# A change to a kernel

A Trainium2 kernel in raw Bass. Each change is traced through the code before it is run; then its result is given, and at the end why.

## The inputs

From the reference program:

~~~python
D_MODEL = 1024
BATCH = 1
SEQ = 512
DEPTH = 2
MLA_HEADS = 4
MLA_Q_LORA = 384
MLA_KV_LORA = 256
MLA_NOPE_DIM = 128
MLA_ROPE_DIM = 64
MLA_V_DIM = 128
MLA_WIDTH = MLA_HEADS * MLA_V_DIM
ROPE_THETA = 10000.0
Q_BLOCK = 128
MLSTM_HEADS = 4
MLSTM_HEAD_DIM = 64
MLSTM_WIDTH = MLSTM_HEADS * MLSTM_HEAD_DIM
MLSTM_CONV = 5
MLSTM_CHUNK = 64
FNET_GROUPS = 4
FNET_GROUP_DIM = 64
FNET_WIDTH = FNET_GROUPS * FNET_GROUP_DIM
MIX_WIDTH = MLA_WIDTH + MLSTM_WIDTH + FNET_WIDTH
IN_SPLITS = (MLA_Q_LORA, MLA_KV_LORA, MLA_ROPE_DIM, MLSTM_WIDTH, MLSTM_WIDTH, MLSTM_WIDTH, 4 * MLSTM_HEADS, FNET_WIDTH)
D_IN = MLA_Q_LORA + MLA_KV_LORA + MLA_ROPE_DIM + 3 * MLSTM_WIDTH + 4 * MLSTM_HEADS + FNET_WIDTH
D_FF = 2816
PLE_DIM = 256
EPS = 1e-6
HEAD_DIM = 64
A_Q_HEADS = 8
A_KV_HEADS = 2
WINDOW = 128
ROPE_DIM = HEAD_DIM // 4
ROPE_THETA_2 = 500000.0
B_HEADS = 4
B_DK = 64
B_DV = 64
C_HEADS = 4
C_DK = 64
C_DV = 64
CONV_WIDTH = 4
CHUNK = 64
C_CONV_CH = C_HEADS * (2 * C_DK + C_DV)
def setup_inputs(seed=0):
    out = dict(first_inputs(seed))
    for name, value in second_inputs(seed + 1).items():
        if name != "x":
            out[name + "_2"] = value
    return out
def setup_inputs(seed=0):
    import zlib
    import numpy as np
    out = dict(_drawn_inputs(seed))
    spreads = {}
    factors = {'ffn1_norm': 4.462,
     'mix_norm': 2.796,
     'mla_q_norm': 8.0,
     'mla_kv_norm': 8.0,
     'mlstm_conv_b': 2.794,
     'mlstm_i_bias': 8.0,
     'mlstm_head_norm': 8.0,
     'mlstm_skip': 8.0,
     'fnet_b': 3.896,
     'ffn2_norm': 5.568,
     'ple_gate_norm': 8.0,
     'ple_post_norm': 4.555,
     'norm_mix_2': 2.685,
     'attn_q_norm_2': 8.0,
     'attn_k_norm_2': 8.0,
     'attn_sinks_2': 200.0,
     'hgrn_out_norm_2': 7.925,
     'gdn_a_log_2': 3.366,
     'gdn_out_norm_2': 7.901,
     'norm_ffn_2': 5.479}
    for name, (base, spread) in spreads.items():
        noise = np.random.default_rng([zlib.crc32(name.encode()), seed]).standard_normal(out[name].shape)
        drawn = base * np.exp(spread * noise) if base else spread * noise
        out[name] = __import__('jax').numpy.asarray(drawn.astype(out[name].dtype))
    for name, factor in factors.items():
        out[name] = (out[name] * factor).astype(out[name].dtype)
    return out
~~~

## The kernel

This version passes the check below. Parts that the changes do not touch are left out, as marked.

~~~python
import math
from contextlib import ExitStack
import numpy as np
import concourse.bass as bass
from concourse import mybir
F32 = mybir.dt.float32
F32R = mybir.dt.float32r
I32 = mybir.dt.int32
ALU = mybir.AluOpType
ACT = mybir.ActivationFunctionType
AX = mybir.AxisListType
P = 128
S = 512
ST = S // P
# ... lines 15 to 19 left out
HD = 64
# ... lines 21 to 85 left out
def pack(columns):
    where, at = {}, 0
# ... lines 88 to 93 left out
    for names in (BLOCK1, BLOCK2):
        at = common
# ... lines 96 to 100 left out
    for name, a in columns.items():
        dst, base = (second, common) if name in BLOCK2 else (first, 0)
        at = where[name][0] - base
# ... lines 104 to 110 left out
def columns_of(table):
    at, out = 0, {}
# ... lines 113 to 120 left out
def program(nc, t, where, ctx):
    def sb(name, shape, dt=F32):
        return ctx.enter_context(nc.sbuf_tensor(name, shape, dt))
# ... lines 124 to 143 left out
    ps = [ctx.enter_context(nc.psum_tensor(f"ps{i}", [P, S], F32)) for i in range(8)]
    V, A, T, G = nc.vector, nc.scalar, nc.tensor, nc.gpsimd
# ... lines 146 to 160 left out
    class Stage:
        last = None
        count = 0
# ... lines 164 to 167 left out
        def sem(self, name):
            if name not in self.sems:
                self.sems[name] = self.held.enter_context(nc.semaphore(f"{name}_{Stage.count}"))
            return self.sems[name]
# ... lines 172 to 194 left out
    class Order:
        def __init__(self, eng, sem):
            self.eng, self.sem, self.count = eng, sem, 0
# ... lines 198 to 201 left out
        def done(self, ins):
            self.tick(ins)
            self.eng.wait_ge(self.sem, self.count)
# ... lines 205 to 219 left out
    def C(name, rows=None, a=0, b=None):
        at, width, r = where[name]
# ... lines 222 to 228 left out
    def col(l, table, name, k=0, rows=P):
        at, width = table[name]
# ... lines 231 to 238 left out
    def split_products(bank, lhs_hi, lhs_lo, rhs_hi, rhs_lo, kt, before=None, first=True, last=True):
# ... lines 240 to 247 left out
        def __init__(self, name, at, kt=DT):
            self.hi = aliased(name + "_hi", [P, kt, S], at)
            self.lo = aliased(name + "_lo", [P, kt, S], at + kt * S)
    class Ring:
        def __init__(self, items):
# ... lines 253 to 256 left out
            self.high_done, self.low_done, self.used = [ctx.enter_context(nc.semaphore(s)) for s in
# ... lines 258 to 266 left out
        def clear(self, sp):
            for sem in self.landed + [self.high_done, self.low_done, self.used]:
# ... lines 269 to 279 left out
        def high(self, act, n):
# ... lines 281 to 286 left out
            if n >= HL:
                act.wait_ge(self.used, n - HL + 1)
            A.activation(self.hi[:, n % HL, 0:size], raw[:, n % RAW, 0:size], ACT.Copy).then_inc(self.high_done, 1)
# ... lines 290 to 355 left out
    class Emit:
# ... lines 357 to 359 left out
        def act(self, act, k):
            if self.dst:
                A.activation(self.dst.hi[:, k, :], h[:, k, :], ACT.Copy, scale=self.gains[k]).then_inc(self.high, 1)
# ... lines 363 to 383 left out
    class ShiftEmit(Emit):
        def __init__(self, st, tag, gains, shifts, dst, whole):
            super().__init__(st, tag, gains, dst)
            self.shifts, self.whole = shifts, whole
            self.sums, self.rooted, self.scaled = [st.sem(tag + n) for n in ("_sums", "_rooted", "_scaled")]
# ... lines 389 to 395 left out
        def pe(self, pe):
            self.summed(pe)
            T.matmul(ps[6][:, :], ones(P), hsq[:, :], start=True, stop=True).then_inc(self.sums, 1)
        def act_finish(self, act):
            act.wait_ge(self.sums, 1)
            A.activation(root, ps[6][:, :], ACT.Sqrt, scale=1.0 / D, bias=self.bias()).then_inc(self.rooted, 1)
            for k in range(DT):
                act.wait_ge(self.scaled, k + 1)
                A.activation(self.dst.hi[:, k, :], self.whole[:, k, :], ACT.Copy).then_inc(self.high, 1)
# ... lines 405 to 414 left out
    class Rstd:
        def __init__(self, st, tag, source):
            self.source = source
            self.shifted = isinstance(source, ShiftEmit)
            self.sums, self.rooted, self.inverted = [st.sem(tag + n) for n in ("_sums", "_rooted", "_inverted")]
        def pe(self, pe, consts=None):
            if consts:
                pe.wait_ge(consts, 16)
            if not self.shifted:
                self.source.summed(pe)
                T.matmul(ps[6][:, :], ones(P), hsq[:, :], start=True, stop=True).then_inc(self.sums, 1)
        def act(self, act):
            if not self.shifted:
                act.wait_ge(self.sums, 1)
                A.activation(root, ps[6][:, :], ACT.Sqrt, scale=1.0 / D, bias=C("eps")).then_inc(self.rooted, 1)
        def dve(self, dve):
            if not self.shifted:
                dve.wait_ge(self.rooted, 1)
            V.reciprocal(R[:, :], root).then_inc(self.inverted, 1)
            dve.wait_ge(self.inverted, 1)
    class Norm:
        def __init__(self, st, name, src, dst, gains, width, space, bank, lhs=None):
# ... lines 437 to 448 left out
            self.inverted = st.sem(name + "_inverted")
# ... lines 450 to 480 left out
        def invert(self, dve):
            dve.wait_ge(self.rooted, 1)
            V.reciprocal(self.rstd, self.root).then_inc(self.inverted, 1)
        def dve_finish(self, dve):
            dve.wait_ge(self.inverted, 1)
# ... lines 486 to 521 left out
    class Tables:
# ... lines 523 to 528 left out
        def act_condition(self, act):
            at = cg["cond"][0]
            A.activation(parg[:, at:at + DT], parg[:, at:at + DT], ACT.Silu).then_inc(self.cond_ready, 1)
# ... lines 532 to 584 left out
    class Adaptive:
        def __init__(self, st, l, half):
            self.l, self.half = l, half
            self.landed, self.scaled, self.added, self.used, self.summed = [
                st.sem(f"a{l}{half}_{n}") for n in ("landed", "scaled", "added", "used", "summed")]
        def sp(self, sp, n):
            if n:
                sp.wait_ge(self.used, n)
            sp.dma_start(aw.rearrange("p a n -> p (a n)"), t["ada"][self.l, n + NADA * self.half, :, :]).then_inc(self.landed, 16)
        def pool(self, pool):
            for n in range(NADA):
# ... lines 596 to 610 left out
                pool.sem_inc(self.used, 1)
# ... lines 612 to 619 left out
    class Embed:
        def __init__(self, st, l):
            self.l = l
            self.done, self.copied, self.squares, self.added = [st.sem("e_" + n) for n in ("done", "copied", "squares", "added")]
            self.sums, self.rooted, self.inverted = [st.sem("e_" + n) for n in ("sums", "rooted", "inverted")]
        def pe(self, pe, n):
            ring.ready(pe, n)
            for j in range(DT):
# ... lines 628 to 633 left out
                split_products(ps[4 + j % 2][:, :], w_(ring.hi), w_(ring.lo), p_[0], p_[1], 2) \
                    .then_inc(self.done if j < DT - 1 else ring.used, 1 if j < DT - 1 else 3)
        def pe_sum(self, pe):
            pe.wait_ge(self.added, DT)
            T.matmul(ps[7][:, :], ones(P), e_sum, start=True, stop=True).then_inc(self.sums, 1)
        def act(self, act, n):
            for j in range(DT):
                if j < DT - 1:
                    act.wait_ge(self.done, j + 1)
                else:
                    act.wait_ge(ring.used, n + 3)
                A.activation(e_at[:, j, :], ps[4 + j % 2][:, :], ACT.Copy).then_inc(self.copied, 1)
# ... lines 646 to 649 left out
        def act_root(self, act):
            act.wait_ge(self.sums, 1)
            A.activation(e_rstd, ps[7][:, :], ACT.Sqrt, scale=1.0 / D, bias=C("eps")).then_inc(self.rooted, 1)
# ... lines 653 to 660 left out
        def dve_invert(self, dve):
            dve.wait_ge(self.rooted, 1)
            V.reciprocal(e_rstd, e_rstd).then_inc(self.inverted, 1)
            dve.wait_ge(self.inverted, 1)
# ... lines 665 to 667 left out
    class FeedForward:
        def __init__(self, st, tag, x, hid, source, emit, scales, adaptive=None, embed=None, tables=None, consts=None, store=False):
# ... lines 670 to 689 left out
        def pe(self, pe):
            n = self.n0
            for c, (t0, nt) in enumerate(CHUNKS):
                for j in range(t0, t0 + nt):
                    for a in range(2):
# ... lines 695 to 697 left out
                        split_products(ps[2 * (j % 2) + a][:, :], ring.tile(ring.hi, n), ring.tile(ring.lo, n),
                                       lambda k: self.x.hi[:, k, :], lambda k: self.x.lo[:, k, :], DT,
                                       self.source.tile_wait(pe) if n == self.n0 else None).then_inc(ring.used, 1)
# ... lines 701 to 708 left out
                for o in range(DT):
# ... lines 710 to 714 left out
                    split_products(ps[4 + o % 2][:, :], ring.tile(ring.hi, n), ring.tile(ring.lo, n),
                                   lambda k: self.hid.hi[:, k, :], lambda k: self.hid.lo[:, k, :], nt,
                                   (lambda k: pe.wait_ge(self.hid_ready, t0 + k + 1)) if o == 0 else None).then_inc(ring.used, 1)
# ... lines 718 to 755 left out
        def dve(self, dve):
            n = self.n0
            for c, (t0, nt) in enumerate(CHUNKS):
                for j in range(t0, t0 + nt):
# ... lines 760 to 762 left out
                    dve.wait_ge(ring.used, n + 1)
# ... lines 764 to 766 left out
                    dve.wait_ge(ring.used, n + 2)
# ... lines 768 to 790 left out
                for o in range(DT):
                    dve.wait_ge(ring.used, n + 1)
# ... lines 793 to 856 left out
    class ProjectOut:
        AHEAD = 4
        BANKS = (4, 5, 2, 3, 4, 5, 4, 5)
        def __init__(self, st, emit, late, gates=None):
# ... lines 861 to 875 left out
        def pe(self, pe):
# ... lines 877 to 882 left out
            for j in range(self.AHEAD):
                self.part(pe, j, self.late.tiles, False, True).then_inc(ring.used, 1)
            for j in range(self.AHEAD, DT):
                ring.ready(pe, self.n0 + j)
                pe.wait_ge(self.h_updated, j - 3 if j < 6 else j - 1)
                self.part(pe, j, self.order, True, True).then_inc(ring.used, 1)
            if isinstance(self.emit, ShiftEmit):
                self.emit.pe(pe)
        def act_high(self, act, i):
            A.activation(ys.hi[:, self.order[i], :], yv[:, self.order[i], :], ACT.Copy).then_inc(self.high, 1)
# ... lines 893 to 918 left out
        def dve(self, dve):
# ... lines 920 to 931 left out
            for j in range(DT):
                dve.wait_ge(ring.used, self.n0 + j + 1)
# ... lines 934 to 940 left out
    class GateEmbed:
# ... lines 942 to 949 left out
        def pe(self, pe):
            for j in range(DT):
# ... lines 952 to 957 left out
                split_products(ps[4 + j % 2][:, :], ring.tile(ring.hi, n), ring.tile(ring.lo, n),
                               lambda k: self.x.hi[:, k, :], lambda k: self.x.lo[:, k, :], DT,
                               self.source.tile_wait(pe) if j == 0 else None).then_inc(ring.used, 1)
# ... lines 961 to 975 left out
        def dve(self, dve):
            for j in range(DT):
# ... lines 978 to 980 left out
                dve.wait_ge(ring.used, self.n0 + j + 1)
# ... lines 982 to 991 left out
    class FinalShift(ShiftEmit):
# ... lines 993 to 1005 left out
        def act(self, act, k):
            if k == 0:
                act.wait_ge(self.weights, 2)
            A.activation(sq[:, k % 2, :], h[:, k, :], ACT.Square, scale=final_w[:, k:k + 1]).then_inc(self.squares, 1)
# ... lines 1010 to 1014 left out
    class FinalNorm:
# ... lines 1016 to 1018 left out
        def act(self, act, j):
# ... lines 1020 to 1026 left out
            if j == 9:
                act.wait_ge(self.summed, 1)
                A.activation(rope_tmp, ps[5][:, :], ACT.Sqrt, scale=1.0 / D, bias=C("eps")).then_inc(self.rooted, 1)
        def dve(self, dve, j):
# ... lines 1031 to 1038 left out
            if j == 10:
                dve.wait_ge(self.rooted, 1)
                V.reciprocal(rope_tmp, rope_tmp).then_inc(self.inverted, 1)
# ... lines 1042 to 1045 left out
        def pool(self, pool):
            pool.wait_ge(self.inverted, 1)
# ... lines 1048 to 1063 left out
    class Project:
# ... lines 1065 to 1071 left out
        def pe(self, pe):
            for j in range(self.count):
# ... lines 1074 to 1077 left out
                split_products(ps[j % 4][:, :], ring.tile(ring.hi, n), ring.tile(ring.lo, n),
                               lambda k: self.x.hi[:, k, :], lambda k: self.x.lo[:, k, :], DT,
                               self.source.tile_wait(pe) if j == 0 else None).then_inc(ring.used, 1)
# ... lines 1081 to 1089 left out
            for i in range(4):
# ... lines 1091 to 1097 left out
                mm.then_inc(ring.used, 1)
# ... lines 1099 to 1108 left out
        def dve_rows(self, dve):
            dve.wait_ge(self.row_rooted, 1)
            V.reciprocal(rowsum[:, 1, :], rowsum[:, 0, :]).then_inc(self.rows_inverted, 1)
        def act_rows(self, act, parts):
            act.wait_ge(self.rows_inverted, 1)
            act.wait_ge(ring.used, self.n0 + self.count + 4)
# ... lines 1115 to 1117 left out
        def dve_finish(self, dve, parts):
            dve.wait_ge(self.rows_inverted, 1)
            dve.wait_ge(ring.used, self.n0 + self.count + 4)
# ... lines 1121 to 1123 left out
    class Project1(Project):
        def __init__(self, st, l, m, x, source, space):
# ... lines 1126 to 1132 left out
            vz = m[8]
# ... lines 1134 to 1137 left out
        def sp(self, sp):
            y, cq, ckv, kr, mx, mo, gi, gf, vz, uq, ukv = self.m
# ... lines 1140 to 1154 left out
        def act(self, act):
            y, cq, ckv, kr, mx, mo, gi, gf, vz, uq, ukv = self.m
# ... lines 1157 to 1176 left out
        def dve(self, dve):
            y, cq, ckv, kr, mx, mo, gi, gf, vz, uq, ukv = self.m
            dst = [cq[:, 0, :], cq[:, 1, :], cq[:, 2, :], ckv[:, 0, :], ckv[:, 1, :], mx[:, 0, 2:2 + S], mx[:, 1, 2:2 + S],
                   mo[:, 0, :], mo[:, 1, :], kr, kr_tmp]
            for j in range(self.count):
# ... lines 1182 to 1188 left out
                dve.wait_ge(ring.used, self.n0 + j + 1)
# ... lines 1190 to 1207 left out
    def mixer1_buffers():
# ... lines 1209 to 1212 left out
        vz = m.get(ST, 640)
# ... lines 1214 to 1236 left out
    def mixer1_attention(l, m, work):
        y, cq, ckv, kr, mx, mo, gi, gf, vz, uq, ukv = m
# ... lines 1239 to 1249 left out
        with Stage() as st:
            done, copied = st.sem("done"), st.sem("copied")
            turned, rotated = st.sem("turned"), st.sem("rotated")
            scores_ready, negmax_ready, exp_ready = st.sem("scores_ready"), st.sem("negmax_ready"), st.sem("exp_ready")
            probs_ready, pT_ready, pT_copied = st.sem("probs_ready"), st.sem("pT_ready"), st.sem("pT_copied")
# ... lines 1255 to 1262 left out
            def _(pe):
                for j in range(14):
                    if j >= 4:
                        pe.wait_ge(copied, j - 3)
                    bank = ps[j % 4][:, :]
# ... lines 1268 to 1288 left out
                for m in range(N + 3):
# ... lines 1290 to 1298 left out
                    if 2 <= m < N + 2:
                        g = m - 2
                        pe.wait_ge(probs_ready, g + 1)
# ... lines 1302 to 1316 left out
            def _(act):
                for j in range(14):
                    if j == 2:
                        act.wait_ge(gate_in, 1)
                        A.activation(soft[0:36, :], absf[0:36, :], ACT.Exp, scale=-1.0).then_inc(gate_out, 1)
                        act.wait_ge(gate_out, 1)
                        A.activation(soft[0:36, :], soft[0:36, :], ACT.Ln, bias=C("one", 36)).then_inc(gate_out, 1)
                    if j == 10:
                        act.wait_ge(gate_in, 2)
                        A.activation(M[0:36, :], M[0:36, :], ACT.Exp, scale=-1.0).then_inc(gate_out, 1)
# ... lines 1327 to 1333 left out
                    A.activation(dst, ps[j % 4][:, :], ACT.Copy).then_inc(copied, 1)
# ... lines 1335 to 1340 left out
                for m in range(N):
# ... lines 1342 to 1346 left out
                    if m % ST == 3 and m >= ST:
                        hd = m // ST - 1
                        act.wait_ge(y_ready, hd + 1)
                        A.activation(y[:, hd, :], ps[4 + hd % 2][:, :], ACT.Copy).then_inc(y_copied, 1)
                act.wait_ge(y_ready, H)
                A.activation(y[:, H - 1, :], ps[4 + (H - 1) % 2][:, :], ACT.Copy).then_inc(y_copied, 1)
            @st.block.vector
            def _(dve):
# ... lines 1355 to 1375 left out
                for m, (dst, src) in enumerate(((rows_a, a), (rows_m, F), (rows_t, M))):
# ... lines 1377 to 1385 left out
                for m in range(N + 3):
# ... lines 1387 to 1398 left out
                    if 1 <= m <= N:
                        g = m - 1
                        dve.wait_ge(exp_ready, g + 1)
                        order.done(V.reciprocal(inv[:, g:g + 1], total[:, g:g + 1]))
                        V.tensor_scalar(prob[:, g % 3, :], prob[:, g % 3, :], inv[:, g:g + 1], None, ALU.mult) \
                         .then_inc(probs_ready, 1)
    def mixer1_mlstm(l, m, work, spectrum):
        part, spec, second, dft, fw = spectrum
        y, cq, ckv, kr, mx, mo, gi, gf, vz, uq, ukv = m
        sp_ = work.copy()
        conv, xc, qk, ws, absf, soft, lf, F, a, M, rows_a, rows_m, rows_t, acol = mlstm_buffers(sp_)
        qks = sp_.get(2, 2, ST, S)
        wgt = sp_.get(4, S)
        thr, larger = conv, absf
        dens, nums = [sp_.get(S), second[:, 0, :]], [sp_.get(S), second[:, 1, :]]
        hsum = sp_.get(2, S)
        groups = [(p, d, e) for p in range(2) for d in range(2) for e in range(2)]
        steps = [(g, j) for g in range(8) for j in (range(ST) if groups[g][1] == 0 else range(ST - 1, -1, -1))]
# ... lines 1417 to 1422 stand in the diff
            return slice(j * P, S) if groups[g][1] == 0 else slice(0, (j + 1) * P)
        with Stage() as st:
            dft_landed, dft_done, dft_copied = st.sem("dft_landed"), st.sem("dft_done"), st.sem("dft_copied")
            evacuated = st.sem("evacuated")
            qk_done, qk_copied = st.sem("qk_done"), st.sem("qk_copied")
            m_spread, arg_ready, exp_ready = st.sem("m_spread"), st.sem("arg_ready"), st.sem("exp_ready")
            weighted, wgt_ready = st.sem("weighted"), st.sem("wgt_ready")
            used, t_spread, thr_ready, dir_ready = st.sem("used"), st.sem("t_spread"), st.sem("thr_ready"), st.sem("dir_ready")
            bounded, inverted = st.sem("bounded"), st.sem("inverted")
# ... lines 1432 to 1435 left out
            def fourier(pe, j, k):
                bank = ps[4][:, :]
# ... lines 1438 to 1444 left out
                if j < 4:
                    mm = T.matmul(bank, vz[:, k, 384 + c * P:384 + (c + 1) * P], dft[:, j % 2, k, :], start=(k == 0), stop=(k == last))
                elif j < 6:
                    mm = T.matmul(bank, C("dft_s") if k else C("dft_c"), part[:, c, k, :], start=(k == 0), stop=(k == last))
                else:
                    mm = T.matmul(bank, fw[:, c, :], spec[:, c, :], start=True, stop=True)
                if k == last:
                    mm.then_inc(dft_done, 1)
            def fourier_copy(act, j):
                act.wait_ge(dft_done, j + 1)
                if j < 6:
                    ins = A.activation(part[:, j // 2, j % 2, :] if j < 4 else spec[:, j - 4, :], ps[4][:, :], ACT.Copy)
# ... lines 1457 to 1459 left out
            def scores(pe, m):
# ... lines 1461 to 1463 left out
                T.matmul(ps[m % 2][:, :], head(1, p, hh, slice(jj * P, (jj + 1) * P)), head(0, p, hh, slice(0, S)),
                         start=True, stop=True).then_inc(qk_done, 1)
            def scores_copy(act, m):
                act.wait_ge(qk_done, m + 1)
                A.activation(qks[:, m // 8, m % 2, m // 2 % ST, :], ps[m % 2][:, :], ACT.Copy).then_inc(qk_copied, 1)
            def spread(pe, g):
                p, d, e = groups[g]
# ... lines 1471 to 1475 left out
            def _(pe):
# ... lines 1477 to 1480 left out
                for s_, (g, j) in enumerate(steps):
                    p, d, e = groups[g]
                    q, k = g // 2, s_ % ST
                    if s_ < 2:
                        scores(pe, 4 + 2 * s_)
                        scores(pe, 5 + 2 * s_)
# ... lines 1487 to 1497 left out
                    else:
# ... lines 1499 to 1501 left out
                        if e == 0:
                            if q:
                                pe.wait_ge(thr_ready, q)
                            T.matmul(ps[7][:, :], pick_pair(36, 5 * d + p), rows_t[0:36, :], start=True, stop=True).then_inc(t_spread, 1)
                    if k == 0:
                        if q == 2:
                            pe.wait_ge(qk_copied, 16)
                        elif q:
                            pe.wait_ge(evacuated, e + 1 if q == 1 else e + 3)
# ... lines 1511 to 1518 stand in the diff
                    act.wait_ge(dir_ready, q - 1)
                top, bottom = slice(0, HD), slice(HD, P)
# ... lines 1521 to 1526 stand in the diff
                    scores_copy(act, m)
                for s_, (g, j) in enumerate(steps):
                    p, d, e = groups[g]
                    q, k = g // 2, s_ % ST
                    act.wait_ge(arg_ready, s_ + 1)
                    A.activation(wgt[:, s_ % 4, span(g, j)], wgt[:, s_ % 4, span(g, j)], ACT.Exp).then_inc(exp_ready, 1)
                    if s_ < 2:
                        scores_copy(act, 4 + 2 * s_)
                        scores_copy(act, 5 + 2 * s_)
                    if k < 2 and 1 <= g <= 4:
                        scores_copy(act, 6 + 2 * g + k)
                    if k == 0 and e == 1:
                        act.wait_ge(t_spread, q + 1)
                        if q >= 2:
                            act.wait_ge(dir_ready, q - 1)
# ... lines 1542 to 1552 stand in the diff
                order.done(V.scalar_tensor_tensor(out=larger, in0=dens[q % 2], scalar=-1.0, in1=thr[:, q % 2, :],
                                                  op0=ALU.mult, op1=ALU.max))
                V.tensor_tensor(dens[q % 2], dens[q % 2], larger, ALU.max).then_inc(bounded, 1)
                dve.wait_ge(bounded, q + 1)
            def invert(dve, q, cols):
                V.reciprocal(dens[q % 2][:, cols], dens[q % 2][:, cols]).then_inc(inverted, 1)
            @st.block.vector
            def _(dve):
                order = Order(dve, st.sem("dve_order"))
                for s_ in range(len(steps) + 1):
                    if s_ < len(steps):
                        g, j = steps[s_]
                        p, d, e = groups[g]
                        r = span(g, j)
                        if s_ % ST == 0:
                            dve.wait_ge(m_spread, g + 1)
                        if s_ >= 4:
                            dve.wait_ge(used, s_ - 3)
                        rc = 32 * d + 2 * p + e
                        V.tensor_scalar(wgt[:, s_ % 4, r], ps[2 + g % 2][:, r], acol[:, j, rc:rc + 1], 0.0, ALU.add, ALU.min) \
                         .then_inc(arg_ready, 1)
                    if s_ >= 1:
                        g, j = steps[s_ - 1]
                        p, d, e = groups[g]
                        r = span(g, j)
                        dve.wait_ge(exp_ready, s_)
                        dve.wait_ge(qk_copied, 8 * p + 2 * j + e + 1)
                        wx = wgt[:, (s_ - 1) % 4, :]
                        V.tensor_tensor(wx[:, r], wx[:, r], qks[:, p, e, j, r], ALU.mult).then_inc(weighted, 1)
                    q, i = divmod(s_, 2 * ST)
                    if 1 <= q < NP and i == 2:
                        bound(dve, order, q - 1)
# ... lines 1585 to 1596 stand in the diff
                for s_, (g, j) in enumerate(steps):
                    d = groups[g][1]
                    wx = wgt[:, s_ % 4, j * P:(j + 1) * P]
                    pool.wait_ge(weighted, s_ + 1)
                    G.tensor_tensor(wx, wx, C("upto") if d == 0 else C("from"), ALU.mult).then_inc(wgt_ready, 1)
                    q, i = divmod(s_, 2 * ST)
                    if q and i == 2 * ST - 1:
                        q -= 1
                        p, d = divmod(q, 2)
                        pool.wait_ge(inverted, 4 * q + 4)
                        if d == 0:
                            G.tensor_tensor(hsum[:, p, :], nums[q % 2], dens[q % 2], ALU.mult).then_inc(dir_ready, 1)
                        else:
                            order.done(G.tensor_tensor(nums[q % 2], nums[q % 2], dens[q % 2], ALU.mult))
                            pool.wait_ge(dir_ready, q)
                            G.tensor_tensor(hsum[:, p, :], hsum[:, p, :], nums[q % 2], ALU.add).then_inc(dir_ready, 1)
        return hsum, xc, mo
# ... lines 1614 to 1625 left out
    w_top, w_nmax, w_total, w_esink, w_inv = [slack.get(8, ST) for _ in range(5)]
# ... lines 1627 to 1639 left out
    NL = len(LEVELS)
    class HeadNorms:
        def __init__(self, st, tag, x, gains, width, space=None, bank=ps[6]):
# ... lines 1643 to 1660 left out
        def dve_invert(self, dve, cols=slice(0, S)):
            dve.wait_ge(self.rooted, 1)
            V.reciprocal(self.rstd[self.rows, cols], self.root[self.rows, cols]).then_inc(self.inverted, 1)
        def pe_spread(self, pe, r, bank, pieces=1):
            pe.wait_ge(self.inverted, pieces)
# ... lines 1666 to 1671 left out
    class Project2(Project):
        def __init__(self, st, l, x, source, final=None):
# ... lines 1674 to 1745 left out
        def act_after(self, act, j):
# ... lines 1747 to 1757 left out
            if j == 8:
                act.wait_ge(self.g_in, 1)
                A.activation(head_root[R4, :], head_root[R4, :], ACT.Exp, scale=-1.0).then_inc(self.g_out, 1)
# ... lines 1761 to 1765 left out
            if j == 10:
# ... lines 1767 to 1769 left out
                A.activation(dcols.rearrange("p j c -> p (j c)"), ps[7][:, 0:ST * 68], ACT.Copy).then_inc(self.cols_ready, 1)
# ... lines 1771 to 1782 left out
            if j == 13:
                act.wait_ge(self.l2.inverted, 1)
                self.win.act_root(act)
            if j == 14:
                act.wait_ge(self.f_in, 1)
                A.activation(flat(taps), flat(taps), ACT.Exp, scale=-1.0).then_inc(self.f_out, 1)
                act.wait_ge(self.f_out, 1)
                A.activation(flat(taps), flat(taps), ACT.Ln, bias=C("one")).then_inc(self.f_out, 1)
            if j == 20:
# ... lines 1792 to 1795 left out
                A.activation(flat(bf), flat(bf), ACT.Sigmoid, scale=-1.0).then_inc(self.f_out, 1)
# ... lines 1797 to 1881 left out
        def dve(self, dve):
            for j in range(self.count):
# ... lines 1884 to 1889 left out
                dve.wait_ge(ring.used, self.n0 + j + 1)
# ... lines 1891 to 1914 left out
    def mixer2(l):
# ... lines 1916 to 1922 left out
        sc = [ytop.get(ST, 2 * P), ytop.get(ST, 2 * P), last_sc]
# ... lines 1924 to 1935 left out
        state = flat(kb)[:, 0:2 * HD].rearrange("p (a c) -> p a c", c=HD)
        vnew = flat(kb)[:, 2 * HD:6 * HD].rearrange("p (a c) -> p a c", c=HD)
        o = gm
        pairs_ = [(j, f) for j in range(4) for f in range(2)]
        steps = [(v, c) for v in range(NL) for c in range(2)]
        turns = [(v, hd) for v in range(NL) for hd in range(H)]
        NS = len(turns)
        sk = c2["sinks"][0]
        def halves(a, c, L):
            v = a[:, c, :].rearrange("p (b a k) -> p b a k", a=2, k=L)
            return v[:, :, 0, :], v[:, :, 1, :]
        def headcols(i):
            return ecol[:, :, 4 * i:4 * i + 4].unsqueeze(3).to_broadcast([P, ST, H, HD])
# ... lines 1949 to 1955 stand in the diff
            own_done, own_copied = st.sem("own_done"), st.sem("own_copied")
            lev_done, lev_copied = st.sem("lev_done"), st.sem("lev_copied")
            tail_in, tail_exp, tail_ready = st.sem("tail_in"), st.sem("tail_exp"), st.sem("tail_ready")
            off_done, off_copied, o_done, o_copied = st.sem("off_done"), st.sem("off_copied"), st.sem("o_done"), st.sem("o_copied")
            hg_gate = st.sem("hg_gate")
            hg_norm = HeadNorms(st, "hg", [hg[:, c, :] for c in range(2)], [col(l, c2, "hgrn_norm")] * 2, HD,
                                Space(REST_AT, 4 * S), ps[2])
# ... lines 1963 to 1974 left out
            def window_pe(pe):
                for m in range(11):
                    g = m - 2
                    if m < 8:
                        j, f = pairs_[m]
                        b = 64 * f
                        if m:
                            pe.wait_ge(masked, 2 * m)
# ... lines 1983 to 1986 left out
                    def turn(half):
                        for q in (2 * half, 2 * half + 1):
                            for a in range(2):
                                mm = T.transpose(ps[2][:, (q % 2) * 256 + a * P:(q % 2) * 256 + (a + 1) * P],
                                                 sc[g % 3][:, q, a * P:(a + 1) * P], C("ident"))
                        mm.then_inc(pT_ready, 1)
                    if 0 <= g < 8:
                        pe.wait_ge(probs_ready, ST * (g + 1))
# ... lines 1995 to 1997 left out
                    if m >= 3:
# ... lines 1999 to 2004 left out
                        for q in range(ST):
                            for a in range(0 if q else 1, 2):
                                mm = T.matmul(ps[3][b:b + 64, q * P:(q + 1) * P], vn[:, q - 1 + a, f * HD:(f + 1) * HD],
# ... lines 2008 to 2014 left out
            def window_act(act):
                for m in range(11):
                    g = m - 2
                    def copy(half):
                        act.wait_ge(pT_ready, 2 * g + half + 1)
                        A.activation(pT[g % 2][half], ps[2][:, :], ACT.Copy).then_inc(pT_copied, 1)
                    if 0 <= g < 8:
                        if g >= 2:
                            act.wait_ge(y_ready, g - 1)
                        copy(0)
                    if m < 8:
                        act.wait_ge(negmax_ready, m + 1)
                        for q in range(ST):
                            A.activation(sc[m % 3][:, q, :], sc[m % 3][:, q, :], ACT.Exp, bias=w_nmax[:, m, q:q + 1],
# ... lines 2029 to 2034 stand in the diff
                        act.wait_ge(y_ready, n + 1)
                        A.activation(yv[64 * f:64 * f + 64, j, :], ps[3][64 * f:64 * f + 64, :], ACT.Copy).then_inc(y_copied, 1)
                    if 0 <= g < 8:
                        copy(1)
                    yield
            def window_dve(dve):
                order = order_a
                for m in range(11):
                    if m < 8:
# ... lines 2044 to 2046 left out
                        for a in range(2):
                            mask = C("window").rearrange("p (q k) -> p q k", q=2) if a == 0 else \
                                C("window", None, 256, 512).unsqueeze(1).to_broadcast([P, 2, 2 * P])
                            V.scalar_tensor_tensor(out=sc[m % 3][:, 2 * a:2 * a + 2, :],
                                                   in0=ps[a][:, :].rearrange("p (q k) -> p q k", q=2),
                                                   scalar=HD ** -0.5, in1=mask, op0=ALU.mult, op1=ALU.add).then_inc(masked, 1)
                        dve.wait_ge(masked, 2 * m + 2)
                        order.done(V.reduce_max(w_top[:, m, :], sc[m % 3][:, :, :], AX.X))
                        V.tensor_scalar(w_nmax[:, m, :], w_top[:, m, :], par2[:, l, sk + m:sk + m + 1], -1.0, ALU.max, ALU.mult) \
                         .then_inc(negmax_ready, 1)
                    if 1 <= m < 9:
# ... lines 2058 to 2067 stand in the diff
                pe.wait_ge(pT_copied, 16)
                pe.wait_ge(y_copied, 8)
                for c in range(2):
                    for j in range(ST):
                        q = slice(j * P, (j + 1) * P)
                        for e, r in enumerate(heads_of):
                            mm = T.matmul(ps[2 * c + e][:, q], kk[r, c, q], bq[r, c, q], start=True, stop=True)
                            if j == ST - 1:
                                mm.then_inc(own_done, 1)
                yield
                for i in range(len(steps) + 3):
                    g = i - 2
                    if 0 <= g < len(steps):
# ... lines 2081 to 2084 left out
                        for j in range(ST):
                            q = slice(j * P, (j + 1) * P)
                            for e, r in enumerate(heads_of):
# ... lines 2088 to 2092 left out
                for c in range(2):
# ... lines 2094 to 2097 left out
                    for e, r in enumerate(heads_of):
                        T.matmul(ps[2 * e][:, 0:P], kd[r, c, 0:P], qd[r, c, P:2 * P], start=True, stop=True)
                    for e, r in enumerate(heads_of):
                        T.matmul(ps[2 * e][:, P:2 * P], kd[r, c, 2 * P:3 * P], qd[r, c, 3 * P:S], start=True, stop=True)
                    for e, r in enumerate(heads_of):
                        T.matmul(ps[2 * e][:, 2 * P:3 * P], far[r, c, 0, :], qd[r, c, 2 * P:3 * P], start=True, stop=True)
                    for e, r in enumerate(heads_of):
                        T.matmul(ps[2 * e][:, 3 * P:S], far[r, c, 0, :], far[r, c, 1, :], start=True, stop=True)
                    for e, r in enumerate(heads_of):
                        T.matmul(ps[2 * e + 1][:, 0:P], kd[r, c, P:2 * P], qd[r, c, 2 * P:3 * P], start=True, stop=True)
                    for e, r in enumerate(heads_of):
# ... lines 2109 to 2134 left out
            def hgrn_act(act):
# ... lines 2136 to 2146 left out
                for c in range(2):
                    for e in range(2):
# ... lines 2149 to 2151 left out
                        A.activation(off[:, hd, 0:512], ps[2 * e][:, :], ACT.Copy).then_inc(off_copied, 1)
                        A.activation(off[:, hd, 512:768], ps[2 * e + 1][:, 0:256], ACT.Copy).then_inc(off_copied, 1)
                    yield
                for c in range(2):
                    act.wait_ge(o_done, c + 1)
                    A.activation(hg[:, c, :], ps[c][:, :], ACT.Copy).then_inc(o_copied, 1)
# ... lines 2158 to 2349 left out
            def delta_act(act):
                for j in range(4):
                    act.wait_ge(nat_done, j + 1)
                    A.activation((kN if j < 2 else vN)[:, 2 * (j % 2):2 * (j % 2) + 2, :].rearrange("p a c -> p (a c)"),
                                 ps[4 + j][:, :], ACT.Copy).then_inc(nat_copied, 1)
# ... lines 2355 to 2364 left out
                for i in range(NS + 1):
                    g = i - 2
                    if g >= H and turns[g][0] < NL - 1:
                        act.wait_ge(tt_done, g - H + 1)
                        A.activation(Tn[:, turns[g][1], :, :].rearrange("p j k -> p (j k)"), ps[7][:, :], ACT.Copy).then_inc(n_updated, 1)
# ... lines 2370 to 2377 left out
                for a in range(2):
                    A.activation(U[:, 2 * a:2 * a + 2, :].rearrange("p a c -> p (a c)"), ps[4 + a][:, :], ACT.Copy).then_inc(u_copied, 1)
                act.wait_ge(w_done, 1)
                for c in range(2):
                    A.activation(WT[:, c, :], ps[6 + c][:, :], ACT.Copy).then_inc(w_copied, 1)
# ... lines 2383 to 2390 left out
            def delta_dve(dve):
# ... lines 2392 to 2436 left out
                for j in range(ST):
# ... lines 2438 to 2448 left out
                    for c in range(2):
                        V.scalar_tensor_tensor(out=state[:, c, :], in0=state[:, c, :], scalar=eGB[:, c, (j + 1) * P - 1:(j + 1) * P],
                                               in1=ps[6][:, c * HD:(c + 1) * HD], op0=ALU.mult, op1=ALU.add).then_inc(s_ready, 1)
# ... lines 2452 to 2516 left out
    with Stage() as st:
# ... lines 2518 to 2537 left out
        def _(pool):
            pool.wait_ge(ring.used, ffn2.n0)
            turn2.pool(pool)
            pool.wait_ge(ring.used, ffn1.n0)
# ... lines 2542 to 2565 left out
    with Stage() as st:
# ... lines 2567 to 2575 left out
        order = Order(V, st.sem("modulation_order"))
# ... lines 2577 to 2586 left out
        def _(pool):
            pool.wait_ge(ring.used, ffn2.n0)
# ... lines 2589 to 2653 left out
def tiles(w, cols=None):
# ... lines 2655 to 2659 left out
    L, n, _, K = a.shape
# ... lines 2661 to 2718 left out
    order = [0, 4, 1, 5, 2, 6, 3, 7]
# ... lines 2720 to 2756 left out
~~~

## The check

Each version is built for the chip and then run in the instruction-level simulator with its race detector on. The run must end, and the outputs must be finite and agree with the reference within bounds. A version can fail by a data race, a semaphore race, a deadlock, NaN or inf, wrong values, a read of memory that it has not written, or a refusal by the build. The simulator fills memory that was never written with NaN and refuses most reads of bytes that still belong to an earlier tile.

## Change 1, to the kernel above

~~~diff
--- before.py
+++ after.py
@@ -1417,6 +1417,8 @@
         NP = 4
         PIECE = S // 4
         sums = lambda q, e: ps[e if q == 2 else 5 + e]
+        last_pieces = [(slice(3 * P, S), 29), (slice(2 * P, 3 * P), 30), (slice(0, 2 * P), 32)]
+        last_banks = (6, 6, 1, 0)
         def head(a_, p, e, cols):
             return qk[64 * e:64 * e + 64, a_, p, cols]
         def span(g, j):
@@ -1511,8 +1513,16 @@
                     pe.wait_ge(wgt_ready, s_ + 1)
                     r = span(g, j)
                     at = 3 * HD * p + HD * e
-                    T.matmul(sums(q, e)[:, r], vz[:, j, at:at + P], wgt[:, s_ % 4, r], start=(k == 0), stop=(k == ST - 1)) \
-                     .then_inc(used, 1)
+                    if g == len(groups) - 1:
+                        if k == 0:
+                            pe.wait_ge(evacuated, 2 * q)
+                        done = slice(j * P, (j + 1) * P)
+                        for i in range(ST - 1, j - 1, -1):
+                            mm = T.matmul(ps[last_banks[j]][:, done], vz[:, i, at:at + P], wgt[:, ST - 1 - i, done],
+                                          start=(i == ST - 1), stop=(i == j))
+                    else:
+                        mm = T.matmul(sums(q, e)[:, r], vz[:, j, at:at + P], wgt[:, s_ % 4, r], start=(k == 0), stop=(k == ST - 1))
+                    mm.then_inc(used, 1)
             def evacuate(act, q, e):
                 act.wait_ge(used, 8 * q + ST * (e + 1))
                 if e == 0 and q >= 2:
@@ -1521,6 +1531,13 @@
                 dst, of = (top, (top, bottom)) if e == 0 else (bottom, (bottom, top))
                 A.activation(nums[q % 2][dst, :], sums(q, e)[of[0], :], ACT.Copy)
                 A.activation(dens[q % 2][dst, :], sums(q, e)[of[1], :], ACT.Copy).then_inc(evacuated, 1)
+            def evacuate_last(act, i):
+                q = NP - 1
+                cols, count = last_pieces[i]
+                act.wait_ge(used, count)
+                bank = ps[(0, 1, 6)[i]]
+                A.activation(nums[q % 2][HD:P, cols], bank[HD:P, cols], ACT.Copy)
+                A.activation(dens[q % 2][HD:P, cols], bank[0:HD, cols], ACT.Copy).then_inc(evacuated, 1)
             @st.block.scalar
             def _(act):
                 for m in range(4):
@@ -1542,11 +1559,14 @@
                         A.activation(thr[:, q % 2, :], ps[7][:, :], ACT.Copy).then_inc(thr_ready, 1)
                     if k == 1 and e == 0 and q:
                         evacuate(act, q - 1, 1)
-                    if k == 2 and e == 1:
+                    if k == (2 if q < NP - 1 else 1) and e == 1:
                         evacuate(act, q, 0)
                     if k == 3:
                         fourier_copy(act, g)
-                evacuate(act, NP - 1, 1)
+                    if s_ == len(steps) - 1:
+                        evacuate_last(act, 0)
+                for i in range(1, len(last_pieces)):
+                    evacuate_last(act, i)
             def bound(dve, order, q):
                 dve.wait_ge(evacuated, 2 * q + 2)
                 dve.wait_ge(thr_ready, q + 1)
@@ -1585,12 +1605,19 @@
                     if 1 <= q < NP and 3 <= i <= 6:
                         invert(dve, q - 1, slice((i - 3) * PIECE, (i - 2) * PIECE))
                 q = NP - 1
-                bound(dve, order, q)
-                invert(dve, q, slice(0, S))
-                dve.wait_ge(inverted, 4 * q + 1)
-                order.done(V.tensor_tensor(nums[q % 2], nums[q % 2], dens[q % 2], ALU.mult))
-                dve.wait_ge(dir_ready, q)
-                V.tensor_tensor(hsum[:, 1, :], hsum[:, 1, :], nums[q % 2], ALU.add)
+                for i, (cols, _) in enumerate(last_pieces):
+                    den, num, most = dens[q % 2][:, cols], nums[q % 2][:, cols], larger[:, cols]
+                    dve.wait_ge(evacuated, 2 * q + 2 + i)
+                    dve.wait_ge(thr_ready, q + 1)
+                    order.done(V.scalar_tensor_tensor(out=most, in0=den, scalar=-1.0, in1=thr[:, q % 2, cols],
+                                                      op0=ALU.mult, op1=ALU.max))
+                    V.tensor_tensor(den, den, most, ALU.max).then_inc(bounded, 1)
+                    dve.wait_ge(bounded, q + 1 + i)
+                    V.reciprocal(den, den).then_inc(inverted, 1)
+                    dve.wait_ge(inverted, 4 * q + 1 + i)
+                    order.done(V.tensor_tensor(num, num, den, ALU.mult))
+                    dve.wait_ge(dir_ready, q)
+                    V.tensor_tensor(hsum[:, 1, cols], hsum[:, 1, cols], num, ALU.add)
             @st.block.gpsimd
             def _(pool):
                 order = Order(pool, st.sem("pool_order"))
@@ -1949,7 +1976,7 @@
         hv = lambda a: a.rearrange("p j (e c) -> p j e c", c=HD)
         with Stage() as st:
             scores_ready, negmax_ready, exp_ready = st.sem("scores_ready"), st.sem("negmax_ready"), st.sem("exp_ready")
-            masked, probs_ready = st.sem("masked"), st.sem("probs_ready")
+            masked, probs_ready, inv_ready = st.sem("masked"), st.sem("probs_ready"), st.sem("inv_ready")
             pT_ready, pT_copied, y_ready, y_copied = (st.sem("pT_ready"), st.sem("pT_copied"), st.sem("y_ready"),
                                                       st.sem("y_copied"))
             diff_ready, decay_ready, x_ready = st.sem("diff_ready"), st.sem("decay_ready"), st.sem("x_ready")
@@ -2029,6 +2056,11 @@
                                          accum_out=w_total[:, m, q:q + 1])
                         A.activation(w_esink[:, m, :], w_nmax[:, m, :], ACT.Exp, bias=par2[:, l, sk + m:sk + m + 1]) \
                          .then_inc(exp_ready, 1)
+                    if 1 <= m < 9:
+                        act.wait_ge(inv_ready, m)
+                        for q in range(ST):
+                            A.activation(sc[(m - 1) % 3][:, q, :], sc[(m - 1) % 3][:, q, :], ACT.Copy,
+                                         scale=w_inv[:, m - 1, q:q + 1]).then_inc(probs_ready, 1)
                     if m >= 3:
                         n = m - 3
                         j, f = pairs_[n]
@@ -2058,10 +2090,7 @@
                         g = m - 1
                         dve.wait_ge(exp_ready, m)
                         order.done(V.tensor_tensor(w_inv[:, g, :], w_total[:, g, :], w_esink[:, g, :], ALU.add))
-                        order.done(V.reciprocal(w_inv[:, g, :], w_inv[:, g, :]))
-                        for q in range(ST):
-                            V.tensor_scalar(sc[g % 3][:, q, :], sc[g % 3][:, q, :], w_inv[:, g, q:q + 1], None, ALU.mult) \
-                             .then_inc(probs_ready, 1)
+                        V.reciprocal(w_inv[:, g, :], w_inv[:, g, :]).then_inc(inv_ready, 1)
                     yield
             def hgrn_pe(pe):
                 pe.wait_ge(masked, 16)
~~~

### Trace

1. Hunks in order.
- Hunk 1 adds `last_pieces` (cols 384:512 count 29, 256:384 count 30, 0:256 count 32) and `last_banks = (6, 6, 1, 0)`.
- Hunk 2 changes group 7 on PE: an added wait on `evacuated`, per-block matmuls into ps[0], ps[1] and ps[6], and one `used` increment per step.
- Hunk 3 adds `evacuate_last`, which reads banks 0, 1, 6 and writes rows 64:128 of `nums`/`dens`.
- Hunk 4 moves `evacuate(act, 3, 0)` from k 2 to k 1 and splits the last evacuation in three.
- Hunk 5 splits the DVE tail by columns (`bounded`, `inverted`, `larger`, `hsum`).
- Hunks 6 to 8 add `inv_ready` and move the probability scaling of `sc` from DVE to ACT.

2. Does group 7 compute the same sums? `groups[7]` is (1, 1, 1), so j runs 3, 2, 1, 0 at s_ = 28..31, and `s_ % 4` is 0..3. Source tile i therefore sits in slot 3-i, which is `wgt[:, ST - 1 - i, done]`. `span` is `slice(0, (j + 1) * P)`, so block j receives contributions from i >= j only.
- s_=28: i=3, block 3, start and stop both true, bank 0.
- s_=29: i=3,2, block 2, bank 1.
- s_=30: i=3,2,1, block 1, bank 6.
- s_=31: i=3..0, block 0, bank 6.

The diagonal block was masked by Pool, and the others are unmasked as before. `at` = 192+64 = 256 as before. The sums agree term for term.

3. Does the second start in bank 6 damage block 1? The Trainium skill's PSUM page says that `first_mm` clears the bits of the whole bank, not its data. Block 1's group finished with i=1 at s_=30, and nothing adds to it later. Block 0's later matmuls touch only columns whose bits its own first matmul set. The data of block 1 stays.

4. Are all `wgt` slots intact when re-read? DVE writes slot `s_ % 4` after `dve.wait_ge(used, s_ - 3)`: at s_=28 it needs used 25, and at s_=31 used 28. Slots 0..3 are last rewritten for steps 28..31 and there is no step 32. PE's `wait_ge(wgt_ready, s_ + 1)` covers exp, multiply and mask of that step and all earlier ones. Slot 0 read at s_=31 was ready at wgt_ready 29.

5. Are banks 0 and 1 free? Their last tenants are the q=2 sums, `ps[e if q == 2 ...]`. `evacuated` counts two per q: q=2 gives 5 and 6. The added `pe.wait_ge(evacuated, 2 * q)` waits for 6, so both are drained. The scores finished earlier, since group 4 began with `qk_copied` 16. Bank 6 was last used by q=1 e=1, count 4, also covered. Bank 5 holds q=3 e=0, 2+g%2 gives bank 3 for the spread, 4 is Fourier, 7 is thresholds. No overlap.

6. Can the wait for 6 deadlock? ACT performs `evacuate(act, 2, 1)` at s_=25 after used 24, with arg_ready 26. DVE reaches arg_ready 26 with used 22. None of these needs PE step 28. `fourier` lines in the PE loop are partly left out, but their position relative to ACT's copies is unchanged, and the ACT copy that precedes s_=25 belongs to g=5.

7. The moved `evacuate(act, 3, 0)` waits used 28, reached by PE step 27, and dir_ready 2. Pool gives dir_ready 2 at its s_=23 after inverted 8. DVE issues inverted 8 at s_=22 (q=2, i=6), so it comes. `nums[1]` and `dens[1]` were last read by that q=1 work on Pool. No wait points forward.

8. The split evacuation. Piece 0 waits used 29 and reads bank 0; piece 1 waits 30 and reads bank 1; piece 2 waits 32 and reads bank 6. While ACT reads bank 0, PE may write 1 and 6, and while it reads bank 1, PE writes 6: different banks. Rows: for e=1 the old code was numerator from bottom, denominator from top, into bottom; `bank[HD:P, cols]` and `bank[0:HD, cols]` repeat this. Counts: q=3 e=0 is 7, the pieces 8, 9, 10.

9. The DVE tail. It waits `2 * q + 2 + i` = 8, 9, 10, matching. ScalarE's queue is FIFO, and 8 increments include the top half's 7. `bounded` stands at 3 after q=0..2, so 4, 5, 6 match `q + 1 + i`. `inverted` stands at 12, so 13, 14, 15 match `4 * q + 1 + i`. Could Pool's wait for 12 be met by anything wrong? All increments come from DVE in order, and it is a minimum. Each read after write has a wait: order.done, bounded, inverted, order.done. `hsum[:, 1]` is written by Pool for q=2 as dir_ready 3, and DVE waits 3. ACT's later pieces touch other columns of `dens` and `nums`. The three slices cover 0:512 once.

10. Window stage: who writes `w_inv` before ACT reads it? DVE's `V.reciprocal(...).then_inc(inv_ready, 1)` follows `order.done` of the sum. At m=1 it is inv_ready 1 for g=0; ACT waits `inv_ready, m` = 1 and scales `sc[0]` with `w_inv[:, 0, q:q+1]`. At m=4: count 4, slot 0, g=3. At m=8: count 8, slot 1, g=7. The range `1 <= m < 9` is the same on both sides.

11. Is ACT's scaling ordered after its own exp? FIFO issue alone would not make the data visible. `exp_ready` rides on the activation after the four exps of m-1; DVE waits `exp_ready, m`, then signals inv_ready, which ACT waits for. The chain closes it. `probs_ready` still gains four per m, so PE's `ST * (g + 1)` holds.

12. Overwriting `sc[m % 3]`: DVE's mask at m follows turns of g=m-3, issued by PE at m-1 after `probs_ready`. Lines 2044-2046 are left out; if their wait follows this PE work, it covers ACT's writes too through probs_ready. ACT's exp of m uses slot m%3, its scaling (m-1)%3, PE's transposes (m-2)%3: distinct.

13. A cycle? ACT m waits DVE m's second half, which waits exp_ready m from ACT m-1. DVE's first half needs the scores PE issues before its turn in round m, with masked 2m from DVE m-1. PE's turn needs probs from ACT m-1. Every edge goes back or is earlier in the round. For m<8 ACT already waited for DVE's negmax of round m; m=8 is the new reach, waiting for inv_ready 8 from DVE round 8, which needs exp_ready 8 of ACT round 7. The code that interleaves these generators with the others is left out, so a cycle through it cannot be excluded entirely.

14. Legality: `ACT.Copy` with a per-partition scale in SBUF, fp32, in place; the ACTIVATE page computes func(scale * in + bias) with such pointers. Arithmetic is the same product. Each reciprocal slice and matmul of 128 columns is legal.

15. Weighing: no fault found in the printed lines. The riskiest new access is PE's write of ps[0] and ps[1] for group 7, closed by `pe.wait_ge(evacuated, 2 * q)`; next is ACT's in-place scale of `sc`, closed by `act.wait_ge(inv_ready, m)`. The residual risk is generator interleaving around m=8. The forecast is a pass.

Verdict before the run: it passes the check (chance of passing: 88 in 100).

### Result

The version passed the check. It also gave the right result on a Trainium2 chip.

## Why change 1 passed

A near version failed with a data race:

~~~text
PsumBankConflict: PSUM bank conflict (core 0): Activation READ(ps6) and the earlier PE WRITE(ps6) both use PSUM bank 6, partitions 64-95, and nothing orders them: the earlier instruction is PE instruction #2214 and engine Activation is only synchronized with PE instructions through #2212.
Prior Instruction I-4543 :  PE Matmult out=[dt.float32@ps6_set+256:[[512, 128], [1, 128]]] in=[dt.float32@arena_49_set+35480:[[39450, 128], [1, 128]], dt.float32@arena_49_set+14856:[[39450, 128], [1, 128]]] start_tensor_calc=False stop_tensor_calc=True tile_size=(128, 128) tile_position=(0, 0)  update:S[used_3]++1
[cut]
~~~

From that version to this one:

~~~diff
--- before.py
+++ after.py
@@ -1418,4 +1418,6 @@
         PIECE = S // 4
         sums = lambda q, e: ps[e if q == 2 else 5 + e]
+        last_pieces = [(slice(3 * P, S), 29), (slice(2 * P, 3 * P), 30), (slice(0, 2 * P), 32)]
+        last_banks = (6, 6, 1, 0)
         def head(a_, p, e, cols):
             return qk[64 * e:64 * e + 64, a_, p, cols]
@@ -1513,7 +1515,9 @@
                     at = 3 * HD * p + HD * e
                     if g == len(groups) - 1:
+                        if k == 0:
+                            pe.wait_ge(evacuated, 2 * q)
                         done = slice(j * P, (j + 1) * P)
                         for i in range(ST - 1, j - 1, -1):
-                            mm = T.matmul(sums(q, e)[:, done], vz[:, i, at:at + P], wgt[:, ST - 1 - i, done],
+                            mm = T.matmul(ps[last_banks[j]][:, done], vz[:, i, at:at + P], wgt[:, ST - 1 - i, done],
                                           start=(i == ST - 1), stop=(i == j))
                     else:
@@ -1528,11 +1532,11 @@
                 A.activation(nums[q % 2][dst, :], sums(q, e)[of[0], :], ACT.Copy)
                 A.activation(dens[q % 2][dst, :], sums(q, e)[of[1], :], ACT.Copy).then_inc(evacuated, 1)
-            last_pieces = [(slice(3 * P, S), 29), (slice(2 * P, 3 * P), 30), (slice(0, 2 * P), 32)]
             def evacuate_last(act, i):
                 q = NP - 1
                 cols, count = last_pieces[i]
                 act.wait_ge(used, count)
-                A.activation(nums[q % 2][HD:P, cols], sums(q, 1)[HD:P, cols], ACT.Copy)
-                A.activation(dens[q % 2][HD:P, cols], sums(q, 1)[0:HD, cols], ACT.Copy).then_inc(evacuated, 1)
+                bank = ps[(0, 1, 6)[i]]
+                A.activation(nums[q % 2][HD:P, cols], bank[HD:P, cols], ACT.Copy)
+                A.activation(dens[q % 2][HD:P, cols], bank[0:HD, cols], ACT.Copy).then_inc(evacuated, 1)
             @st.block.scalar
             def _(act):
~~~

The easiest break was the overlap itself: ScalarE evacuates finished columns while TensorE still computes later blocks. In the near version every group 7 block went to `sums(q, e)`, which for q=3, e=1 is `ps[6]`. The message names a PE write at `ps6_set+256`, `start_tensor_calc=False stop_tensor_calc=True`. That matches block 2 with i=2, the second matmul of step 29. The reader is likely `evacuate_last(act, 0)`, whose wait for `used` 29 covers step 28 only, which fits "only synchronized with PE instructions through #2212". Its columns 384:512 are disjoint from 256:384, yet the conflict stands.

The deciding rule is in the message and in the Trainium skill's PSUM page: a TensorE write and a ScalarE read in one bank and quadrant need an order, whatever the columns.

Here `last_banks = (6, 6, 1, 0)` puts block 3 in bank 0, block 2 in bank 1, and blocks 1 and 0 in bank 6. `bank = ps[(0, 1, 6)[i]]` reads them after `used` 29, 30 and 32, so each bank is finished before its read. `pe.wait_ge(evacuated, 2 * q)`, a wait for 6, keeps the q=2 sums in banks 0 and 1 until they are drained. A version with the new banks but without that wait was not run.

The trace in hindsight. The forecast was right. Step 8 decided it, by comparing the bank each piece reads with the banks PE may still write; step 5 closed the reuse of banks 0 and 1 with the wait for 6. Step 12 rested on left-out lines for the overwrite of `sc`, and step 13 left the generator interleaving open. The pass settles the simulator's view of both doubts for this build, and the correct chip run shows no hang there. Step 6 leaned on the partly left-out placement of `fourier`, and that too built no cycle.

To carry over. When an evacuation from PSUM is split so that it overlaps the matmuls still producing the rest, check that each piece's bank and quadrants receive no write beyond the count it waits for unless that write is ordered after the read, and that any borrowed bank is drained first; disjoint columns do not help.
